# A change to a kernel

A Trainium2 kernel in raw Bass. Each change is traced through the code before it is run; then its result is given, and at the end why.

## The inputs

From the reference program:

~~~python
D_MODEL = 1024
BATCH = 1
SEQ = 1024
DEPTH = 1
HEAD_DIM = 64
N_HEADS = 8
N_KV_HEADS = 2
GQA_GROUP = N_HEADS // N_KV_HEADS
ATTN_WIDTH = N_HEADS * HEAD_DIM
KV_WIDTH = N_KV_HEADS * HEAD_DIM
POOL_WIDTH = D_MODEL // 2
POOL_WINDOWS = (2, 4, 8, 16)
N_POOL_GROUPS = len(POOL_WINDOWS)
POOL_GROUP_DIM = POOL_WIDTH // N_POOL_GROUPS
MAX_POOL_WINDOW = max(POOL_WINDOWS)
IN_WIDTH = ATTN_WIDTH + 2 * KV_WIDTH + POOL_WIDTH
MIX_WIDTH = ATTN_WIDTH + POOL_WIDTH
WINDOW = 128
BLOCK = 128
ROT_DIM = HEAD_DIM // 4
ROPE_THETA = 500000.0
D_FF = 4 * D_MODEL
N_MOD = 6
EPS = 1e-6
MAX_START = 1024
kernel_name = "hybrid_swa_sink_pool_adaln_block"
_drawn_inputs = setup_inputs
def setup_inputs(seed: int = 0) -> dict:
    key = jax.random.key(seed)
    ks = jax.random.split(key, 20)
    f32 = jnp.float32
    nrm = lambda k, shape, s: jax.random.normal(k, shape, f32) * s
    x = nrm(ks[0], (BATCH, SEQ, D_MODEL), 1.0)
    c = nrm(ks[1], (BATCH, D_MODEL), 1.0)
    start = jax.random.randint(ks[2], (BATCH, 1), 0, MAX_START, dtype=jnp.int32)
    positions = (start + jnp.arange(SEQ, dtype=jnp.int32)[None, :]).astype(jnp.int32)
    return {
        "x": x,
        "c": c,
        "positions": positions,
        "w_ada": nrm(ks[3], (DEPTH, D_MODEL, N_MOD * D_MODEL), 0.5 * D_MODEL ** -0.5),
        "b_ada": nrm(ks[4], (DEPTH, N_MOD * D_MODEL), 0.01),
        "norm1_g": 1.0 + nrm(ks[5], (DEPTH, D_MODEL), 0.05),
        "w_in": nrm(ks[6], (DEPTH, D_MODEL, IN_WIDTH), D_MODEL ** -0.5),
        "q_norm_g": 1.0 + nrm(ks[7], (DEPTH, HEAD_DIM), 0.05),
        "k_norm_g": 1.0 + nrm(ks[8], (DEPTH, HEAD_DIM), 0.05),
        "attn_sinks": nrm(ks[9], (DEPTH, N_HEADS), 0.5),
        "pool_w": nrm(ks[10], (DEPTH, N_POOL_GROUPS, POOL_GROUP_DIM, POOL_GROUP_DIM), POOL_GROUP_DIM ** -0.5),
        "pool_scale": 1.0 + nrm(ks[11], (DEPTH, POOL_WIDTH), 0.1),
        "w_o": nrm(ks[12], (DEPTH, MIX_WIDTH, D_MODEL), MIX_WIDTH ** -0.5),
        "norm2_g": 1.0 + nrm(ks[13], (DEPTH, D_MODEL), 0.05),
        "w_mlp_in": nrm(ks[14], (DEPTH, D_MODEL, D_FF), D_MODEL ** -0.5),
        "w_mlp_out": nrm(ks[15], (DEPTH, D_FF, D_MODEL), D_FF ** -0.5),
    }
def setup_inputs(seed=0):
    import zlib
    import numpy as np
    out = dict(_drawn_inputs(seed))
    spreads = {}
    factors = {'b_ada': 3.505,
     'norm1_g': 5.162,
     'q_norm_g': 8.0,
     'k_norm_g': 8.0,
     'attn_sinks': 200.0,
     'pool_scale': 2.726,
     'norm2_g': 7.256}
    for name, (base, spread) in spreads.items():
        noise = np.random.default_rng([zlib.crc32(name.encode()), seed]).standard_normal(out[name].shape)
        drawn = base * np.exp(spread * noise) if base else spread * noise
        out[name] = __import__('jax').numpy.asarray(drawn.astype(out[name].dtype))
    for name, factor in factors.items():
        out[name] = (out[name] * factor).astype(out[name].dtype)
    return out
~~~

## The kernel

This version passes the check below. Parts that the changes do not touch are left out, as marked.

~~~python
from contextlib import ExitStack
import concourse.bass as bass
import numpy as np
from concourse import mybir
P = 128
F32 = mybir.dt.float32
F32R = mybir.dt.float32r
BF16 = mybir.dt.bfloat16
I32 = mybir.dt.int32
ALU = mybir.AluOpType
ACT = mybir.ActivationFunctionType
AX_X = mybir.AxisListType.X
HEAD_DIM = 64
# ... lines 14 to 22 left out
SH1, SC1, G1, SH2, SC2, G2 = range(6)
# ... lines 24 to 33 left out
def build(nc, x, c, positions, w_ada, b_ada, norm1_g, w_in, q_norm_g, k_norm_g, attn_sinks,
          pool_w, pool_scale, w_o, norm2_g, w_mlp_in, w_mlp_out, out):
    S, D = x.shape[1], x.shape[2]
    IN = w_in.shape[2]
    FF = w_mlp_in.shape[2]
    NH = attn_sinks.shape[1]
    PW = pool_scale.shape[1]
    AW = NH * HEAD_DIM
    KVW = (IN - AW - PW) // 2
    NKV = KVW // HEAD_DIM
    G = NH // NKV
    NP = pool_w.shape[1]
    NT = S // P
    KD = D // P
    NBLK = FF // FB
    NK = KD // 2
# ... lines 50 to 52 left out
    QKV = AW + 2 * KVW
    SCALE = HEAD_DIM ** -0.5
# ... lines 55 to 62 left out
    with ExitStack() as ctx:
        def sem(name):
            return ctx.enter_context(nc.semaphore(name))
        def sb(name, shape, dt=F32):
            return ctx.enter_context(nc.sbuf_tensor(name, shape, dt))
        KB = 1024
        def over(name, shape, at, dt=F32):
            with ExitStack() as hold:
                if at:
                    hold.enter_context(nc.sbuf_tensor(name + "_below", [P, at // 4], F32))
                return hold.enter_context(nc.sbuf_tensor(name, shape, dt))
        ident = sb("ident", [P, P])
        ones = sb("ones", [P, P])
        small = sb("small", [P, 256])
        cols = sb("cols", [P, 72])
        a1, b1, a2, b2 = (small[:, 8 * j:8 * j + 8] for j in range(4))
        silu = small[:, 32:40]
        ctmp = small[:, 40:48]
# ... lines 81 to 86 left out
        sink = small[:, 100:108]
        nsink = small[:, 108:116]
# ... lines 89 to 95 left out
        AT_SLOTS, AT_RAW, AT_ACC, AT_R, AT_H, AT_TOP = 0, 32 * KB, 48 * KB, 52 * KB, 132 * KB, 196 * KB
        slots = over("slots", [P, NT, D], AT_SLOTS)
        raw = over("raw", [P, RING, 1024], AT_RAW)
        acc = over("acc", [P, D], AT_ACC)
        with ExitStack() as mix_ctx:
            mix_ctx.enter_context(nc.sbuf_tensor("below_mix", [P, AT_R // 4], F32))
            def mb(name, shape, dt=F32):
                return mix_ctx.enter_context(nc.sbuf_tensor(name, shape, dt))
            wih = mb("w_in_hi", [P, KD, IN], F32R)
            wil = mb("w_in_lo", [P, KD, IN], F32R)
            xh = mb("xh", [P, 2, D])
            hTh = mb("hT_hi", [P, KD, P], F32R)
# ... lines 108 to 118 left out
            poolw = mb("pool_w", [P, NP, P])
# ... lines 120 to 122 left out
            gqk = mb("gqk", [P, 2, HEAD_DIM])
# ... lines 124 to 139 left out
        TL = over("t_sums_lo", [P, 3, NK, HS], AT_SLOTS, F32R)
        TH = over("t_sums_hi", [P, 3, NK, HS], AT_R + 36 * KB, F32R)
# ... lines 142 to 159 left out
        psum = ctx.enter_context(nc.psum_tensor("psum", [P, 8, 512], F32))
        windows = psum[:, 1:3, 0:2 * BAND].rearrange("p b (g s) -> p b g s", s=BAND)
        def bank(j):
            return psum[:, j, :]
        def banks(j):
            return psum[:, j:j + 2, :].rearrange("p b n -> p (b n)")
# ... lines 166 to 168 left out
        stream += [("wqkv", k) for k in range(KD)]
# ... lines 170 to 176 left out
        place = {piece: n for n, piece in enumerate(stream)}
        assert EARLY % WIDE == RING and (len(stream) - EARLY) % RING == 0
# ... lines 179 to 184 stand in the diff
            if n < EARLY:
                return n % WIDE, n // WIDE + 1, n - WIDE
            m = n - EARLY
            return m % RING, EARLY_USE + m // RING + 1, n - RING
        def piece_at(n):
# ... lines 190 to 196 stand in the diff
        cols_ready = sem("cols_ready")
        exp_c = sem("exp_c")
# ... lines 199 to 201 left out
        poolw_ready = sem("poolw_ready")
        posf_ready = sem("posf_ready")
        mask_ready = sem("mask_ready")
        mod_summed = sem("mod_summed")
        job_summed = sem("job_summed")
        g1_in = sem("g1_in")
        mod_turned = sem("mod_turned")
        sc1_turned = sem("sc1_turned")
        mod_taken = sem("mod_taken")
        wu_hi, wu_lo = sem("wu_hi"), sem("wu_lo")
        wqkv_hi, wqkv_lo = sem("wqkv_hi"), sem("wqkv_lo")
        wo_hi = sem("wo_hi")
# ... lines 214 to 220 stand in the diff
        q_done, kv_done = sem("q_done"), sem("kv_done")
        q_squared, kv_squared, qk_sums, qk_root = sem("q_squared"), sem("kv_squared"), sem("qk_sums"), sem("qk_root")
# ... lines 223 to 273 left out
        DOWN = ("P1", "P6", "P2", "P7", "P5", "P4", "P3")
# ... lines 275 to 329 left out
        def op2_made(eng, n):
            if n in POOL_STEPS:
                eng.wait_ge(op2_lo_pool, POOL_STEPS.index(n) + 1)
            else:
                eng.wait_ge(op2_lo_dve, n + 1 - sum(m < n for m in POOL_STEPS))
        class Chain:
            def __init__(self, eng, s, base=0):
                self.eng, self.s, self.n, self.base = eng, s, 0, base
            def step(self, ins):
                ins.then_inc(self.s, 1)
                self.n += 1
            def wait(self):
                self.eng.wait_ge(self.s, self.base + self.n)
        def x2_part(i):
            return 0 if i < 4 else 1 if i < 7 else 2
        def landed(eng, piece):
            n = place[piece]
            buf, use, _ = buffer_of(n)
            eng.wait_ge(raw_in[buf], 16 * use)
            return piece_at(n)
        def wo_lo_made(eng, k):
            if k in WO_DVE:
                eng.wait_ge(wo_lo_dve, WO_DVE.index(k) + 1)
            else:
                eng.wait_ge(wo_lo_pool, WO_POOL.index(k) + 1)
        def freed(eng, n):
            before = buffer_of(n)[2]
# ... lines 357 to 364 stand in the diff
                eng.wait_ge(x2_ready, k + 1)
            elif kind == "wo":
                wo_lo_made(eng, k)
            else:
                eng.wait_ge({"wu": wu_lo, "wqkv": wqkv_lo}[kind], k + 1)
        def source(kind, k):
            if kind == "wu":
                return win[:, 2 * k:2 * k + 2, QKV:IN]
            if kind == "wqkv":
                return win[:, k, 0:QKV]
# ... lines 375 to 390 left out
        rows = pr[:, 0, :, :].rearrange("p h n -> p (h n)")[:, 0:P]
        posi = pr[:, 1, :, :].rearrange("p h n -> p (h n)")[:, 0:P].bitcast(I32)
        scale_row = pr[:, 1, :, :].rearrange("p h n -> p (h n)")[:, 512:1024]
        cin = small[:, 192:200]
        acc_sc = squares[:, :]
# ... lines 396 to 398 left out
        def _(sp):
            def load(n):
                kind, k = stream[n]
                freed(sp, n)
                sp.dma_start(target(kind, piece_at(n)), source(kind, k)).then_inc(raw_in[buffer_of(n)[0]], 16)
            def load_x(t):
                if t >= 2:
                    sp.wait_ge(h_lo, 2 * (t - 1))
                sp.dma_start(xh[:, t % 2, :], x_rows[t * P:(t + 1) * P, :]).then_inc(x_in[t % 2], 16)
            sp.dma_start(cin, c[0].rearrange("(p k) -> p k", k=KD)).then_inc(c_in, 16)
            first_job = place[("sh2", 0)]
            for n in range(first_job):
# ... lines 411 to 418 stand in the diff
                        load(first_job + 4 * t + j)
            def keep_x2(i):
                sp.wait_ge(x2_ready, i + 1)
                sp.dma_start(x2_scr[i], slots[:, i, :]).then_inc(x2_kept[x2_part(i)], 16)
            for n in range(place[("wo", 0)], len(stream)):
                kind, k = stream[n]
                if (kind, k) == ("wo", 4):
                    sp.wait_ge(kv_done, NT)
                    sp.dma_start(g1b[:, :], b_ada[:, G1 * D:G1 * D + D].to_broadcast([P, D])).then_inc(g1_in, 16)
# ... lines 428 to 543 left out
            sp.wait_ge(out_quad[2], 64)
        @block.scalar
# ... lines 546 to 560 stand in the diff
                    act.wait_ge(x_squared, t)
                nc.scalar.activation(junk, xh[:, t % 2, :], ACT.Square,
                                     accum_out=ssx[:, t:t + 1]).then_inc(x_squared, 1)
            def scale_x(t):
# ... lines 565 to 591 stand in the diff
                    act.wait_ge(pv_done, 2 * i + kv - 1)
                for blk in range(1 if i == 0 else 2):
                    nc.scalar.copy(pTh[:, kv, blk, :, :].rearrange("p h q -> p (h q)"), bank(4 + blk)).then_inc(pT_hi, 1)
            def shift_attn(i, kv):
# ... lines 596 to 598 left out
                for e in range(2):
                    ins = nc.scalar.copy(dst[64 * e:64 * e + 64, 2 * kv:2 * kv + 2, :],
                                         o[64 - 64 * e:128 - 64 * e, :, e, :])
                ins.then_inc(attn_shifted, 1)
            def exps(i, kv):
                act.wait_ge(max_ready, 2 * i + kv + 1)
                w = P if i == 0 else 2 * P
                for h in range(G):
                    hh = kv * G + h
                    nc.scalar.activation(pr[:, kv, h, 0:w], pr[:, kv, h, 0:w], ACT.Exp,
                                         bias=negm[:, hh:hh + 1], scale=SCALE, accum_out=den[:, hh:hh + 1])
                nc.scalar.activation(es[:, kv * G:kv * G + G], earg[:, kv * G:kv * G + G], ACT.Exp).then_inc(exped, 1)
            def hi_qk(i):
# ... lines 612 to 618 left out
                nc.scalar.copy(kT[:, :, 0, i % 2, :],
                               psum[:, 2, 0:NKV * P].rearrange("p (g n) -> p g n", g=NKV)).then_inc(qk_hi, 1)
            def keep_pout(i):
                act.wait_ge(pout_done, i + 1)
                nc.scalar.copy(slots[:, i, D - PW:D], bank(7)).then_inc(pout_kept, 1)
            def hi_wo(k):
                a = landed(act, ("wo", k))
                nc.scalar.copy(woh[:, k, :], a).then_inc(wo_hi, 1)
            def hi_mix(i, h):
# ... lines 628 to 633 left out
                nc.scalar.copy(mTh[:, 4 * h:4 * h + 4, :],
                               slots[:, i, 512 * h:512 * h + 512].rearrange("p (k n) -> p k n", n=P)).then_inc(mix_hi, 1)
            for t in range(NT):
# ... lines 637 to 639 left out
                if t >= 2:
                    act.wait_ge(band_done, t - 1)
# ... lines 642 to 654 stand in the diff
                    act.wait_ge(qk_sums, t)
                nc.scalar.activation(squares[:, 0:AW], bank(6), ACT.Square).then_inc(q_squared, 1)
# ... lines 657 to 659 left out
                nc.scalar.activation(squares[:, AW:AW + KVW], psum[:, 3, 0:KVW], ACT.Square).then_inc(kv_squared, 1)
                if t >= 4:
                    act.wait_ge(pv_done, 2 * (t - 2))
                nc.scalar.copy(vv[:, t % 4, :, 0, :],
                               psum[:, 3, KVW:2 * KVW].rearrange("p (g d) -> p g d", g=NKV)).then_inc(v_hi, 1)
                if t == NT - 1:
                    hi_mix(0, 0)
                if t >= 2:
# ... lines 668 to 674 stand in the diff
                act.wait_ge(x_squared, min(t + 2, NT))
                nc.scalar.copy(pooledT[:, :].rearrange("p (b g s) -> p b g s", b=2, s=P),
# ... lines 677 to 696 left out
            def scale_x2(i):
                act.wait_ge(x2_root, i + 1)
                nc.scalar.activation(hx[:, :], slots[:, i, :], ACT.Copy, scale=r2[:, i:i + 1]).then_inc(x2_scaled, 1)
# ... lines 700 to 702 left out
            def make_h2_half(i):
                act.wait_ge(x2_turned, 2 * i + 2)
                for j in range(4):
                    k = NK + j
                    ins = nc.scalar.activation(h2F[:, i, 1, k, :], x2T_bank(i, 1)[:, j * P:(j + 1) * P], ACT.Identity,
                                               bias=b2[:, k:k + 1], scale=a2[:, k:k + 1])
# ... lines 709 to 870 left out
            for b in range(HEAD, NBLK):
                last = b + 1 == NBLK
# ... lines 873 to 891 left out
            for n in range(5, STEPS):
                hi_step(n)
                if n == NBLK + 4:
                    for j in range(4):
                        act.wait_ge(tile_done, 4 * (NBLK - 1) + j + 1)
                        nc.scalar.copy(yR[:, j, :], bank(j)).then_inc(y_first, 1)
        @block.vector
        def _(dve):
            own_d = Chain(dve, own["dve"])
            v = nc.vector
            v.memset(ones[:, :], 1.0).then_inc(ident_made, 1)
            dve.wait_ge(exp_c, 1)
            own_d.step(v.tensor_scalar(ctmp, ctmp, 1.0, None, ALU.add))
# ... lines 905 to 912 stand in the diff
                    v.tensor_scalar(target_acc, a, silu[:, 0:1], None, ALU.mult).then_inc(done, 1)
                else:
                    v.scalar_tensor_tensor(out=target_acc, in0=a, scalar=silu[:, k:k + 1], in1=target_acc,
                                           op0=ALU.mult, op1=ALU.add).then_inc(done, 1)
            def angles():
# ... lines 918 to 924 left out
                own_d.wait()
                own_d.step(v.tensor_scalar(a1_, a0, float(1 / (2 * np.pi)), ROUND_MAGIC, ALU.mult, ALU.add))
                own_d.wait()
                own_d.step(v.tensor_scalar(a2_, a1_, -ROUND_MAGIC, None, ALU.add))
                own_d.wait()
                for part in (TWO_PI_1, TWO_PI_2, TWO_PI_3):
                    own_d.step(v.scalar_tensor_tensor(out=a0, in0=a2_, scalar=-part, in1=a0, op0=ALU.mult, op1=ALU.add))
                    own_d.wait()
                own_d.step(v.tensor_scalar(a0, a0, PI_LIMIT, -PI_LIMIT, ALU.min, ALU.max))
                own_d.wait()
                own_d.step(v.tensor_scalar(a3, a0, -1.0, None, ALU.mult))
                own_d.wait()
# ... lines 937 to 1004 stand in the diff
                    dve.wait_ge(pT_hi, p_blocks(i, kv, blk))
                    v.tensor_tensor(pTl[:, kv, blk, :, :].rearrange("p h q -> p (h q)"), bank(4 + blk),
                                    pTh[:, kv, blk, :, :].rearrange("p h q -> p (h q)").bitcast(F32),
                                    ALU.subtract).then_inc(pT_lo, 1)
            def add_attn(i, kv):
                dve.wait_ge(attn_shifted, 2 * i + kv + 1)
                o = attn_bank(i, kv).rearrange("p (m e q) -> p m e q", e=2, q=P)
                for e in range(2):
                    r = slice(64 * e, 64 * e + 64)
# ... lines 1014 to 1061 left out
            def add_carry(t):
                dve.wait_ge(pooled_kept, t + 1)
                c4 = carry[:, :, :].rearrange("p (b g) s -> p b g s", b=2)
                if t >= 1:
                    head = pooledT[:, :].rearrange("p (b g s) -> p b g s", b=2, s=P)[:, :, :, 0:MAX_WINDOW]
                    dve.wait_ge(carry_kept, t)
                    v.tensor_tensor(head, head, c4, ALU.add).then_inc(carry_added, 1)
                    dve.wait_ge(carry_added, t)
                v.tensor_copy(c4, windows[:, :, :, P:BAND]).then_inc(carry_kept, 1)
            def add_job_pieces(pieces):
                for n in pieces:
# ... lines 1073 to 1079 stand in the diff
            for t in range(NT):
                if t >= 2:
                    maxes(t - 2, 0)
# ... lines 1083 to 1089 stand in the diff
                    own_d.wait()
                    if t == 4:
                        own_d.step(v.scalar_tensor_tensor(out=a2, in0=a2, scalar=1.0, in1=cols[:, 56:64],
                                                          op0=ALU.add, op1=ALU.mult))
                        own_d.wait()
# ... lines 1095 to 1111 left out
                v.tensor_reduce(ssq, squares[:, 0:AW + KVW]
                                .rearrange("p (h d) -> p h d", d=HEAD_DIM), AX_X, ALU.add).then_inc(qk_sums, 1)
# ... lines 1114 to 1127 left out
                v.tensor_tensor(qkn[:, 0:NH, :], bank(6).rearrange("p (h d) -> p h d", d=HEAD_DIM),
                                bcast(rq[:, 0:NH], 2, HEAD_DIM), ALU.mult).then_inc(q_normed, 1)
# ... lines 1130 to 1142 left out
            def make_h2_half(i):
                dve.wait_ge(x2_turned, 2 * i + 1)
                for k in range(NK):
                    ins = v.tensor_scalar(h2F[:, i, 1, k, :], x2T_bank(i, 0)[:, k * P:(k + 1) * P],
                                          a2[:, k:k + 1], b2[:, k:k + 1], ALU.mult, ALU.add)
                ins.then_inc(h2_half[0], 1)
            def make_x2(i):
                dve.wait_ge(wo_used, 2 * i + 2)
                v.tensor_tensor(slots[:, i, :], banks(1 if i % 2 else 6), g1b[:, :], ALU.mult).then_inc(x2_gated, 1)
                a = landed(dve, ("x", i))
                dve.wait_ge(x2_gated, i + 1)
# ... lines 1154 to 1160 stand in the diff
                if k == 0:
                    v.tensor_scalar(acc[:, :], g2in[:, :], silu[:, 0:1], None, ALU.mult).then_inc(job_summed, 1)
                else:
# ... lines 1164 to 1170 stand in the diff
            maxes(NT - 2, 0)
            lo_wo(2)
# ... lines 1173 to 1176 left out
            lo_wo(4)
            lo_qk(NT - 1)
# ... lines 1179 to 1185 stand in the diff
            dve.wait_ge(mod_taken, 4)
            make_x2(0)
# ... lines 1188 to 1208 left out
            def sum_pair(j):
# ... lines 1210 to 1215 left out
                at = slice(j * P, (j + 1) * P)
# ... lines 1217 to 1368 left out
            def gather(n):
                name, first = DOWN[n], 4 * (n % 2)
# ... lines 1371 to 1408 left out
            for j in range(4):
                y_done("E", j)
                v.tensor_tensor(yU[:, j, :], yU[:, j, :], g2b[:, HS:D], ALU.mult).then_inc(y_mixed, 1)
# ... lines 1412 to 1414 left out
            for j in range(4):
                dve.wait_ge(tile_done, 4 * (STEPS - LAST) + LAST * (j + 1))
                y_done("Ex", j)
                v.tensor_tensor(yU[:, j, :], bank(j), yU[:, j, :], ALU.add).then_inc(y_mixed, 1)
        @block.gpsimd
        def _(pool):
# ... lines 1421 to 1423 left out
            own_p.wait()
            g.affine_select(out=ident[:, :], in_=ident[:, :], compare_op=ALU.not_equal, fill=1.0, base=0,
# ... lines 1426 to 1436 stand in the diff
                                       pattern=[[1, P]], channel_multiplier=-1))
            own_p.step(g.affine_select(out=mask[:, P:2 * P], in_=mask[:, P:2 * P], compare_op=ALU.is_ge, fill=MASKED, base=0,
                                       pattern=[[-1, P]], channel_multiplier=1))
            own_p.wait()
            g.tensor_copy(mask[:, 2 * P:3 * P], mask[:, 0:P]).then_inc(mask_ready, 1)
            def band_of(i, cut, base):
                w, n = POOL_WINDOWS[i], cut.shape[1]
                own_p.step(g.affine_select(out=cut, in_=cut, compare_op=ALU.is_ge, fill=0.0, base=base,
                                           pattern=[[1, n]], channel_multiplier=-1))
                own_p.wait()
                own_p.step(g.affine_select(out=cut, in_=cut, compare_op=ALU.is_ge, fill=0.0, base=w - 1 - base,
                                           pattern=[[-1, n]], channel_multiplier=1))
                own_p.wait()
# ... lines 1450 to 1454 left out
            own_p.wait()
            for i, w in enumerate(POOL_WINDOWS):
                for s in range(w - 1):
                    own_p.step(g.memset(band[:, i, s:s + 1], float(np.float32(1.0) / np.float32(s + 1))))
                own_p.wait()
                band_of(i, band[:, i, 0:P], 0)
                own_p.step(less_token(i, P))
                own_p.wait()
                own_p.step(g.memset(band[:, i, P:BAND], 1.0 / w))
                own_p.wait()
# ... lines 1465 to 1468 left out
            def normalise(i, kv):
                pool.wait_ge(den_ready, 2 * i + kv + 1)
                w = P if i == 0 else 2 * P
                r = slice(kv * G, kv * G + G)
                g.tensor_tensor(pr[:, kv, :, 0:w], pr[:, kv, :, 0:w], bcast(rden[:, r], 2, w), ALU.mult).then_inc(normed, 1)
            def root(dst, src, n, done):
                own_p.step(g.tensor_scalar(dst, src, 1.0 / n, EPS, ALU.mult, ALU.add))
                own_p.wait()
                g.tensor_tensor(dst, dst, mhalf[:, 0:dst.shape[1]], ALU.pow).then_inc(done, 1)
            def root_x(t):
# ... lines 1479 to 1486 stand in the diff
                                ALU.subtract).then_inc(wo_lo_pool, 1)
# ... lines 1488 to 1494 stand in the diff
                pool.wait_ge(qk_sums, t + 1)
                if t >= 1:
                    pool.wait_ge(k_normed, t)
                root(rq, ssq, HEAD_DIM, qk_root)
# ... lines 1499 to 1501 left out
                own_p.step(g.tensor_tensor(qkn[:, 0:NH, :], qkn[:, 0:NH, :], bcast(gqk[:, 0, :], 1, NH), ALU.mult))
                own_p.step(g.tensor_tensor(qkn[:, NH:NHD, :], qkn[:, NH:NHD, :], bcast(gqk[:, 1, :], 1, 2 * NKV), ALU.mult))
                own_p.wait()
# ... lines 1505 to 1510 left out
                own_p.wait()
                own_p.step(g.tensor_tensor(part[:, :, 0, :], rot[:, 0, :, 0, :], rot[:, 0, :, 1, :], ALU.subtract))
                g.tensor_tensor(part[:, :, 1, :], rot[:, 1, :, 0, :], rot[:, 1, :, 1, :], ALU.add).then_inc(qk_roped, 1)
                if t == 0:
                    pool.wait_ge(band_done, 1)
                    for i, w in enumerate(POOL_WINDOWS):
                        own_p.step(g.memset(band[:, i, 0:w], 1.0 / w))
                        own_p.wait()
# ... lines 1519 to 1597 left out
        def _(pe):
            mm = nc.tensor.matmul
# ... lines 1600 to 1605 left out
            def turn_x(t):
                pe.wait_ge(x_scaled, t + 1)
                for k in range(KD):
                    ins = tr(banks(6 if t == 0 else 1)[:, k * P:(k + 1) * P], xh[:, t % 2, k * P:(k + 1) * P])
                ins.then_inc(x_turned, 1)
            def keep_clock(n):
                for _ in range(n):
                    mm(psum[:, 5, 0:P], ident[:, :], ident[:, :], start=True, stop=True)
            def turn_sums(o, sums):
                for k in range(o.shape[1] // P):
                    ins = tr(o[:, k * P:(k + 1) * P], sums[:, k * P:(k + 1) * P])
                return ins
# ... lines 1618 to 1667 left out
            def pool_out(i):
                if i == 0:
                    pe.wait_ge(poolw_ready, 1)
# ... lines 1671 to 1681 left out
            def turn_qk(i):
                pe.wait_ge(qk_roped, i + 1)
                pe.wait_ge(carry_kept, i + 1)
                for m in range(NH // 2):
                    tr(bank(1)[:, m * P:(m + 1) * P], qkn[:, 2 * m:2 * m + 2, :].rearrange("p h d -> p (h d)"))
                for e in range(NKV):
                    ins = tr(psum[:, 2, e * P:(e + 1) * P], qkn[:, NH + 2 * e:NH + 2 * e + 2, :].rearrange("p h d -> p (h d)"))
                ins.then_inc(qk_turned, 1)
            def pool_windows(t):
                pe.wait_ge(u_kept, t + 1)
# ... lines 1692 to 1717 stand in the diff
                    pe.wait_ge(job_summed, 4 * t)
                    pe.wait_ge(carry_kept, t)
                    turn_sums(banks(1), acc).then_inc(mod_turned, 1)
                if t >= 2:
                    score(t - 2, 1)
                if t in (2, 4):
                    pe.wait_ge(mod_taken, t // 2 + 1)
# ... lines 1725 to 1728 left out
                project(bank(6), 0, AW, t).then_inc(q_done, 1)
# ... lines 1730 to 1737 left out
                project(psum[:, 3, 0:2 * KVW], AW, QKV, t).then_inc(kv_done, 1)
# ... lines 1739 to 1843 left out
            def up_product(b, name):
# ... lines 1845 to 1864 left out
                for k in range(NK):
                    if name in ("P5", "P6", "P4"):
                        x = {"P5": 0, "P6": 1, "P4": 2}[name]
                        h, l, to = TH[:, x, k, :], TL[:, x, k, :], bank(o)
                    else:
                        i, kk = {"P1": (0, k), "P2": (0, NK + k), "P3": (NK, NK + k), "P7": (NK, k)}[name]
                        h, l = h2T[:, i:i + 4, 0, kk, :], h2T[:, i:i + 4, 1, kk, :]
                        to = bank(o).rearrange("p (i s) -> p i s", s=P)
# ... lines 1873 to 1907 left out
            for b in range(HEAD, NBLK):
                for name in UP_NEXT:
                    up_product(b, name)
                    n = b - HEAD - KD - 1
                    if n in (0, 1) and name == "P6":
                        at = 3 if b % 2 else 7
# ... lines 1914 to 1916 left out
            def down_tile(n, j):
                name, p, f = step_name(n), n // NBLK, n % NBLK
                first = 4 * (p % 2)
# ... lines 1920 to 1933 left out
                cut = slice(j * P, (j + 1) * P)
# ... lines 1935 to 1958 left out
~~~

## The check

Each version is built for the chip and then run in the instruction-level simulator with its race detector on. The run must end, and the outputs must be finite and agree with the reference within bounds. A version can fail by a data race, a semaphore race, a deadlock, NaN or inf, wrong values, a read of memory that it has not written, or a refusal by the build. The simulator fills memory that was never written with NaN and refuses most reads of bytes that still belong to an earlier tile.

## Change 1, to the kernel above

~~~diff
--- before.py
+++ after.py
@@ -179,6 +179,7 @@
         EARLY_USE = EARLY // WIDE + 1
         MLP_USE = EARLY_USE + (len(stream) - 4 - EARLY) // RING
         WO_POOL, WO_DVE = (0, 5, 6), (1, 2, 3, 4, 7)
+        SC1_DVE = 6
         adaln_jobs = ("sh2", "sc2", "g1", "g2")
         mod_of = {"sh1": SH1, "sc1": SC1, "g1": G1, "sh2": SH2, "sc2": SC2, "g2": G2}
         def buffer_of(n):
@@ -190,7 +191,9 @@
             s = buffer_of(n)[0]
             return raw[:, s, :] if s < RING else slots[:, s - RING, :]
         raw_in = [sem(f"raw_in{s}") for s in range(WIDE)]
-        c_in, params_in = sem("c_in"), sem("params_in")
+        c_in, rows_in, params_in = sem("c_in"), sem("rows_in"), sem("params_in")
+        silu_ready = sem("silu_ready")
+        sh1_used, sc1_used = sem("sh1_used"), sem("sc1_used")
         x_in = [sem("x_in0"), sem("x_in1")]
         ident_made = sem("ident_made")
         rows_turned = sem("rows_turned")
@@ -214,7 +217,8 @@
         wo_lo_pool, wo_lo_dve = sem("wo_lo_pool"), sem("wo_lo_dve")
         x_squared, x_root, x_scaled = sem("x_squared"), sem("x_root"), sem("x_scaled")
         x_turned = sem("x_turned")
-        h_made, h_hi, h_lo = sem("h_made"), sem("h_hi"), sem("h_lo")
+        a1_ready = sem("a1_ready")
+        h_half, h_hi, h_lo = [sem("h_half0"), sem("h_half1")], sem("h_hi"), sem("h_lo")
         u_done, u_kept = sem("u_done"), sem("u_kept")
         band_done, pooled_kept, pout_done, pout_kept = sem("band_done"), sem("pooled_kept"), sem("pout_done"), sem("pout_kept")
         carry_added, carry_kept = sem("carry_added"), sem("carry_kept")
@@ -357,8 +361,14 @@
             if before < 0:
                 return
             kind, k = stream[before]
-            if kind in ("sh1", "sc1"):
-                eng.wait_ge(mod_summed, k + 1 + (KD if kind == "sc1" else 0) + (kind == "sc1" and k == KD - 1))
+            if kind == "sh1":
+                eng.wait_ge(sh1_used, k + 1)
+            elif kind == "sc1" and k < SC1_DVE:
+                eng.wait_ge(mod_summed, k + 1)
+            elif kind == "sc1" and k < KD - 1:
+                eng.wait_ge(sc1_used, k + 1 - SC1_DVE)
+            elif kind == "sc1":
+                eng.wait_ge(sc1_turned, 2)
             elif kind in adaln_jobs:
                 eng.wait_ge(job_summed, KD * adaln_jobs.index(kind) + k + 1)
             elif kind == "x":
@@ -411,8 +421,15 @@
                 load(n)
                 if n == 7:
                     load_x(0)
+                if n == place[("wqkv", 3)]:
+                    load_x(1)
+            sp.dma_start(scale_row, pool_scale.to_broadcast([P, PW])).then_inc(params_in, 16)
+            sp.dma_start(poolw[:, :, :], pool_w[0].rearrange("g c d -> c g d")).then_inc(params_in, 16)
+            sp.dma_start(gqk[:, 0, :], q_norm_g.to_broadcast([P, HEAD_DIM])).then_inc(params_in, 16)
+            sp.dma_start(gqk[:, 1, :], k_norm_g.to_broadcast([P, HEAD_DIM])).then_inc(params_in, 16)
+            sp.dma_start(sink, attn_sinks.to_broadcast([P, NH])).then_inc(params_in, 16)
             for t in range(NT):
-                if t + 1 < NT:
+                if 1 <= t and t + 1 < NT:
                     load_x(t + 1)
                 if t < 6:
                     for j in range(4):
@@ -546,15 +563,10 @@
         def _(act):
             act.wait_ge(c_in, 16)
             nc.scalar.activation(ctmp, cin, ACT.Exp, scale=-1.0).then_inc(exp_c, 1)
-            act.dma_start(rows[0:48, :], b_ada[0].rearrange("(j p) -> j p", p=P)).then_inc(params_in, 16)
-            act.dma_start(rows[48:56, :], norm1_g[0].rearrange("(j p) -> j p", p=P)).then_inc(params_in, 16)
-            act.dma_start(rows[56:64, :], norm2_g[0].rearrange("(j p) -> j p", p=P)).then_inc(params_in, 16)
-            act.dma_start(posi[64:72, :], positions[0].rearrange("(j p) -> j p", p=P)).then_inc(params_in, 16)
-            act.dma_start(scale_row, pool_scale.to_broadcast([P, PW])).then_inc(params_in, 16)
-            act.dma_start(poolw[:, :, :], pool_w[0].rearrange("g c d -> c g d")).then_inc(params_in, 16)
-            act.dma_start(gqk[:, 0, :], q_norm_g.to_broadcast([P, HEAD_DIM])).then_inc(params_in, 16)
-            act.dma_start(gqk[:, 1, :], k_norm_g.to_broadcast([P, HEAD_DIM])).then_inc(params_in, 16)
-            act.dma_start(sink, attn_sinks.to_broadcast([P, NH])).then_inc(params_in, 16)
+            act.dma_start(rows[0:48, :], b_ada[0].rearrange("(j p) -> j p", p=P)).then_inc(rows_in, 16)
+            act.dma_start(rows[48:56, :], norm1_g[0].rearrange("(j p) -> j p", p=P)).then_inc(rows_in, 16)
+            act.dma_start(rows[56:64, :], norm2_g[0].rearrange("(j p) -> j p", p=P)).then_inc(rows_in, 16)
+            act.dma_start(posi[64:72, :], positions[0].rearrange("(j p) -> j p", p=P)).then_inc(rows_in, 16)
             def square_x(t):
                 act.wait_ge(x_in[t % 2], 16 * (t // 2 + 1))
                 if t >= 1:
@@ -565,27 +577,41 @@
                 act.wait_ge(x_root, t + 1)
                 nc.scalar.activation(xh[:, t % 2, :], xh[:, t % 2, :], ACT.Copy,
                                      scale=rx[:, t:t + 1]).then_inc(x_scaled, 1)
-            def hi_h(t):
+            def make_h_half():
+                act.wait_ge(a1_ready, 2)
+                act.wait_ge(x_turned, 1)
+                for k in range(NK, KD):
+                    ins = nc.scalar.activation(xh[:, 0, k * P:(k + 1) * P], banks(6)[:, k * P:(k + 1) * P],
+                                               ACT.Identity, bias=b1[:, k:k + 1], scale=a1[:, k:k + 1])
+                ins.then_inc(h_half[1], 1)
+            def hi_h(t, h):
                 if t >= 1:
                     act.wait_ge(kv_done, t)
-                for h in range(2):
-                    if t == 0 and h == 1:
-                        hi_wu(3)
-                    act.wait_ge(h_made, 2 * t + h + 1)
-                    nc.scalar.copy(hTh[:, 4 * h:4 * h + 4, :], xh[:, t % 2, 512 * h:512 * h + 512]
-                                   .rearrange("p (k n) -> p k n", n=P)).then_inc(h_hi, 1)
+                act.wait_ge(h_half[h], t + 1)
+                nc.scalar.copy(hTh[:, 4 * h:4 * h + 4, :], xh[:, t % 2, 512 * h:512 * h + 512]
+                               .rearrange("p (k n) -> p k n", n=P)).then_inc(h_hi, 1)
             def hi_wu(j):
                 a = landed(act, ("wu", j))
                 nc.scalar.copy(wih[:, 2 * j:2 * j + 2, QKV:IN], a.rearrange("p (k n) -> p k n", k=2)).then_inc(wu_hi, 1)
+            def hi_wqkv(k):
+                a = landed(act, ("wqkv", k))
+                nc.scalar.copy(wih[:, k, 0:QKV], a[:, 0:QKV]).then_inc(wqkv_hi, 1)
             square_x(0)
             scale_x(0)
             hi_wu(0)
+            make_h_half()
+            hi_h(0, 0)
             hi_wu(1)
+            hi_h(0, 1)
             hi_wu(2)
-            hi_h(0)
-            for k in range(KD):
-                a = landed(act, ("wqkv", k))
-                nc.scalar.copy(wih[:, k, 0:QKV], a[:, 0:QKV]).then_inc(wqkv_hi, 1)
+            hi_wu(3)
+            for k in range(5):
+                hi_wqkv(k)
+            square_x(1)
+            hi_wqkv(5)
+            hi_wqkv(6)
+            scale_x(1)
+            hi_wqkv(7)
             def hi_pT(i, kv):
                 act.wait_ge(p_turned, 2 * i + kv + 1)
                 if i >= 1:
@@ -642,13 +668,13 @@
                 nc.scalar.copy(usb[:, t % 2, :], bank(0)).then_inc(u_kept, 1)
                 if t >= 1:
                     keep_pout(t - 1)
-                if t + 1 < NT:
+                if 1 <= t and t + 1 < NT:
                     square_x(t + 1)
                 if t >= 1:
                     hi_qk(t - 1)
                 if t >= 2:
                     exps(t - 2, 1)
-                if t + 1 < NT:
+                if 1 <= t and t + 1 < NT:
                     scale_x(t + 1)
                 act.wait_ge(q_done, t + 1)
                 if t >= 1:
@@ -668,7 +694,8 @@
                     hi_pT(t - 2, 1)
                     shift_attn(t - 2, 0)
                 if t + 1 < NT:
-                    hi_h(t + 1)
+                    hi_h(t + 1, 0)
+                    hi_h(t + 1, 1)
                 else:
                     hi_wo(0)
                 act.wait_ge(band_done, t + 1)
@@ -905,8 +932,8 @@
             own_d.wait()
             own_d.step(v.reciprocal(ctmp, ctmp))
             own_d.wait()
-            own_d.step(v.tensor_tensor(silu, cin, ctmp, ALU.mult))
-            own_d.wait()
+            v.tensor_tensor(silu, cin, ctmp, ALU.mult).then_inc(silu_ready, 1)
+            dve.wait_ge(silu_ready, 1)
             def add_piece(target_acc, piece, k, done):
                 a = landed(dve, piece)
                 if k == 0:
@@ -937,68 +964,67 @@
                 own_d.step(v.tensor_tensor(a3, a3, a0, ALU.max))
                 own_d.wait()
                 v.tensor_scalar(a1_, a3, -1.0, float(np.pi / 2), ALU.mult, ALU.add).then_inc(angles_ready, 1)
-            for n in range(2 * KD):
-                if n >= 1:
-                    dve.wait_ge(mod_summed, n)
-                if n < KD:
-                    add_piece(acc[:, :], ("sh1", n), n, mod_summed)
-                elif n < 2 * KD - 1:
-                    add_piece(acc_sc, ("sc1", n - KD), n - KD, mod_summed)
-                else:
-                    a = landed(dve, ("sc1", KD - 1))
-                    for h in range(2):
-                        cut = slice(512 * h, 512 * h + 512)
-                        v.scalar_tensor_tensor(out=acc_sc[:, cut], in0=a[:, cut], scalar=silu[:, KD - 1:KD],
-                                               in1=acc_sc[:, cut], op0=ALU.mult, op1=ALU.add).then_inc(mod_summed, 1)
-                if n == KD:
-                    dve.wait_ge(params_in, 16 * 9)
-                    v.tensor_copy(rows[64:72, :], posi[64:72, :]).then_inc(posf_ready, 1)
-                    own_d.step(v.tensor_scalar(nsink, sink, -1.0, None, ALU.mult))
-                    v.tensor_tensor(poolw[:, :, :].rearrange("p g d -> p (g d)"),
-                                    poolw[:, :, :].rearrange("p g d -> p (g d)"), scale_row, ALU.mult).then_inc(poolw_ready, 1)
-                if n == KD + 2:
+            dve.wait_ge(rows_in, 16 * 4)
+            v.tensor_copy(rows[64:72, :], posi[64:72, :]).then_inc(posf_ready, 1)
+            for k in range(SC1_DVE):
+                if k >= 1:
+                    dve.wait_ge(mod_summed, k)
+                add_piece(acc_sc, ("sc1", k), k, mod_summed)
+                if k == SC1_DVE - 2:
                     dve.wait_ge(rows_turned, 1)
                     v.tensor_copy(cols[:, :], psum[:, 4, 0:72]).then_inc(cols_ready, 1)
-                if n == 2 * KD - 4:
-                    dve.wait_ge(cols_ready, 1)
-                    dve.wait_ge(mod_turned, 1)
-                    v.tensor_reduce(b1, banks(0).rearrange("p (k n) -> p k n", n=P), AX_X, ALU.add).then_inc(mod_taken, 1)
-                    dve.wait_ge(mod_taken, 1)
-                    own_d.step(v.tensor_tensor(b1, b1, cols[:, 8 * SH1:8 * SH1 + 8], ALU.add))
+            dve.wait_ge(cols_ready, 1)
+            dve.wait_ge(sh1_used, KD)
+            v.tensor_tensor(b1.rearrange("p (h k) -> p h k", h=2), psum[:, 0:2, 0:4],
+                            cols[:, 8 * SH1:8 * SH1 + 8].rearrange("p (h k) -> p h k", h=2), ALU.add).then_inc(mod_taken, 1)
             def scale_1(h):
                 c4 = slice(4 * h, 4 * h + 4)
                 dve.wait_ge(sc1_turned, h + 1)
-                own_d.step(v.tensor_reduce(a1[:, c4], bank(2 + h).rearrange("p (k n) -> p k n", n=P), AX_X, ALU.add))
-                own_d.wait()
-                own_d.step(v.tensor_tensor(a1[:, c4], a1[:, c4],
+                own_d.step(v.tensor_tensor(a1[:, c4], psum[:, 2 + h, 0:4],
                                            cols[:, 8 * SC1 + 4 * h:8 * SC1 + 4 * h + 4], ALU.add))
                 own_d.wait()
-                own_d.step(v.scalar_tensor_tensor(out=a1[:, c4], in0=a1[:, c4], scalar=1.0,
-                                                  in1=cols[:, 48 + 4 * h:52 + 4 * h], op0=ALU.add, op1=ALU.mult))
-                own_d.wait()
+                v.scalar_tensor_tensor(out=a1[:, c4], in0=a1[:, c4], scalar=1.0, in1=cols[:, 48 + 4 * h:52 + 4 * h],
+                                       op0=ALU.add, op1=ALU.mult).then_inc(a1_ready, 1)
             def make_h(t, h):
                 if h == 0:
                     dve.wait_ge(x_turned, t + 1)
+                if t == 0:
+                    dve.wait_ge(a1_ready, 1)
+                    dve.wait_ge(mod_taken, 1)
                 for k in range(4 * h, 4 * h + 4):
                     ins = v.tensor_scalar(xh[:, t % 2, k * P:(k + 1) * P], banks(6 if t == 0 else 1)[:, k * P:(k + 1) * P],
                                           a1[:, k:k + 1], b1[:, k:k + 1], ALU.mult, ALU.add)
-                ins.then_inc(h_made, 1)
+                ins.then_inc(h_half[h], 1)
             def lo_h(t, h):
                 dve.wait_ge(h_hi, 2 * t + h + 1)
                 v.tensor_tensor(hTl[:, 4 * h:4 * h + 4, :],
                                 xh[:, t % 2, 512 * h:512 * h + 512].rearrange("p (k n) -> p k n", n=P),
                                 hTh[:, 4 * h:4 * h + 4, :].bitcast(F32), ALU.subtract).then_inc(h_lo, 1)
-            scale_1(0)
-            make_h(0, 0)
-            scale_1(1)
-            lo_h(0, 0)
-            make_h(0, 1)
-            lo_h(0, 1)
-            for k in range(KD):
+            def lo_wu(j):
+                a = landed(dve, ("wu", j))
+                dve.wait_ge(wu_hi, j + 1)
+                v.tensor_tensor(wil[:, 2 * j:2 * j + 2, QKV:IN], a.rearrange("p (k n) -> p k n", k=2),
+                                wih[:, 2 * j:2 * j + 2, QKV:IN].bitcast(F32), ALU.subtract).then_inc(wu_lo, 1)
+            def lo_wqkv(k):
                 a = landed(dve, ("wqkv", k))
                 dve.wait_ge(wqkv_hi, k + 1)
                 v.tensor_tensor(wil[:, k, 0:QKV], a[:, 0:QKV], wih[:, k, 0:QKV].bitcast(F32), ALU.subtract).then_inc(wqkv_lo, 1)
+            scale_1(0)
+            scale_1(1)
+            make_h(0, 0)
+            lo_wu(0)
+            lo_h(0, 0)
+            lo_wu(1)
+            lo_h(0, 1)
+            lo_wu(2)
+            lo_wu(3)
+            for k in range(KD):
+                lo_wqkv(k)
             angles()
+            dve.wait_ge(params_in, 16 * 5)
+            own_d.step(v.tensor_scalar(nsink, sink, -1.0, None, ALU.mult))
+            v.tensor_tensor(poolw[:, :, :].rearrange("p g d -> p (g d)"),
+                            poolw[:, :, :].rearrange("p g d -> p (g d)"), scale_row, ALU.mult).then_inc(poolw_ready, 1)
             def lo_pT(i, kv):
                 nb = 1 if i == 0 else 2
                 for blk in range(nb):
@@ -1073,7 +1099,7 @@
                     if n >= 1:
                         dve.wait_ge(job_summed, n)
                     if n in (8, 16):
-                        dve.wait_ge(mod_turned, n // 8 + 1)
+                        dve.wait_ge(mod_turned, n // 8)
                     add_piece(acc[:, :], (adaln_jobs[n // 8], n % 8), n % 8, job_summed)
             early_pieces = ([], range(2, 5), range(7, 8), range(10, 12), range(14, 16), range(18, 20), range(22, 24), [])
             late_pieces = (range(0, 2), range(5, 7), range(8, 10), range(12, 14), range(16, 18), range(20, 22), [], [])
@@ -1083,7 +1109,7 @@
                 add_job_pieces(early_pieces[t])
                 if t in (2, 4):
                     dst, m = (b2, SH2) if t == 2 else (a2, SC2)
-                    dve.wait_ge(mod_turned, t // 2 + 1)
+                    dve.wait_ge(mod_turned, t // 2)
                     v.tensor_reduce(dst, banks(1).rearrange("p (k n) -> p k n", n=P), AX_X, ALU.add).then_inc(mod_taken, 1)
                     dve.wait_ge(mod_taken, t // 2 + 1)
                     own_d.step(v.tensor_tensor(dst, dst, cols[:, 8 * m:8 * m + 8], ALU.add))
@@ -1154,7 +1180,7 @@
                 v.tensor_tensor(slots[:, i, :], slots[:, i, :], a, ALU.add).then_inc(x2_ready, 1)
             def add_g2(k):
                 if k == 0:
-                    dve.wait_ge(mod_turned, 4)
+                    dve.wait_ge(mod_turned, 3)
                 else:
                     dve.wait_ge(job_summed, 24 + k)
                 dve.wait_ge(g2_in, 16 * (k + 1))
@@ -1164,7 +1190,7 @@
                     v.scalar_tensor_tensor(out=acc[:, :], in0=g2in[:, :], scalar=silu[:, k:k + 1], in1=acc[:, :],
                                            op0=ALU.mult, op1=ALU.add).then_inc(job_summed, 1)
             def keep_g2(n, at):
-                dve.wait_ge(mod_turned, 5 + n)
+                dve.wait_ge(mod_turned, 4 + n)
                 dve.wait_ge(g2_in, 16 * (KD + 1))
                 v.tensor_tensor(g2b[:, HS * n:HS * n + HS], bank(at), g2in[:, HS * n:HS * n + HS],
                                 ALU.add).then_inc(mod_taken, 1)
@@ -1179,7 +1205,7 @@
             dens(NT - 2, 1)
             lo_pT(NT - 2, 0)
             lo_wo(7)
-            dve.wait_ge(mod_turned, 4)
+            dve.wait_ge(mod_turned, 3)
             dve.wait_ge(g1_in, 16)
             v.tensor_tensor(g1b[:, :], banks(1), g1b[:, :], ALU.add).then_inc(mod_taken, 1)
             lo_mix(1, 0)
@@ -1426,11 +1452,6 @@
                             pattern=[[-1, P]], channel_multiplier=1).then_inc(ident_made, 1)
             own_p.step(g.memset(mhalf, -0.5))
             pool.wait_ge(ident_made, 2)
-            def lo_wu(j):
-                a = landed(pool, ("wu", j))
-                pool.wait_ge(wu_hi, j + 1)
-                g.tensor_tensor(wil[:, 2 * j:2 * j + 2, QKV:IN], a.rearrange("p (k n) -> p k n", k=2),
-                                wih[:, 2 * j:2 * j + 2, QKV:IN].bitcast(F32), ALU.subtract).then_inc(wu_lo, 1)
             own_p.step(g.memset(mask[:, 0:2 * P], 0.0))
             own_p.wait()
             own_p.step(g.affine_select(out=mask[:, 0:P], in_=mask[:, 0:P], compare_op=ALU.is_gt, fill=MASKED, base=0,
@@ -1479,8 +1500,7 @@
                 pool.wait_ge(x_squared, t + 1)
                 root(rx[:, t:t + 1], ssx[:, t:t + 1], D, x_root)
             root_x(0)
-            for j in range(KD // 2):
-                lo_wu(j)
+            root_x(1)
             def lo_wo(k):
                 pool.wait_ge(wo_hi, k + 1)
                 g.tensor_tensor(wol[:, k, :], piece_at(place[("wo", k)]), woh[:, k, :].bitcast(F32),
@@ -1488,7 +1508,7 @@
             for t in range(NT):
                 if t >= 2:
                     normalise(t - 2, 0)
-                if t + 1 < NT:
+                if 1 <= t and t + 1 < NT:
                     root_x(t + 1)
                 if t >= 2:
                     normalise(t - 2, 1)
@@ -1692,26 +1712,42 @@
                 if t < 2:
                     pe.wait_ge(consts_made, t + 1)
                 if t + 1 < NT:
-                    pe.wait_ge(h_made, 2 * (t + 2))
+                    for h in range(2):
+                        pe.wait_ge(h_half[h], t + 2)
                 else:
                     pe.wait_ge(qk_lo, t)
                 for j in range(NP):
                     ins = mm(windows[:, j // 2, j % 2, :], usb[:, t % 2, j * P:(j + 1) * P], band[:, j, :],
                              start=True, stop=True)
                 ins.then_inc(band_done, 1)
+            def column_sum(at, n, a, by, first, last):
+                to = psum[:, at + n // 4, n % 4:n % 4 + 1]
+                return mm(to, a[:, n * P:(n + 1) * P], by, start=first and n % 4 == 0, stop=last, skip_group_check=True)
             pe.wait_ge(ident_made, 2)
-            turn_x(0)
-            pe.wait_ge(params_in, 16 * 9)
+            pe.wait_ge(silu_ready, 1)
+            for k in range(KD):
+                a = landed(pe, ("sh1", k))
+                for n in range(KD):
+                    ins = column_sum(0, n, a, silu[:, k:k + 1], k == 0, k == KD - 1)
+                ins.then_inc(sh1_used, 1)
             pe.wait_ge(posf_ready, 1)
             tr(psum[:, 4, 0:72], rows[0:72, :], 72).then_inc(rows_turned, 1)
-            pe.wait_ge(mod_summed, KD)
-            turn_sums(banks(0), acc).then_inc(mod_turned, 1)
-            pe.wait_ge(mod_summed, 2 * KD - 3)
+            turn_x(0)
+            pe.wait_ge(mod_summed, SC1_DVE - 3)
             keep_clock(10)
+            a = landed(pe, ("sc1", SC1_DVE))
+            for n in range(KD):
+                ins = column_sum(2, n, a, silu[:, SC1_DVE:SC1_DVE + 1], True, False)
+            ins.then_inc(sc1_used, 1)
+            pe.wait_ge(mod_summed, SC1_DVE)
+            for n in range(KD):
+                column_sum(2, n, acc_sc, ones[:, 0:1], False, False)
+            a = landed(pe, ("sc1", KD - 1))
             for h in range(2):
-                pe.wait_ge(mod_summed, 2 * KD + h)
-                turn_sums(bank(2 + h), acc_sc[:, 512 * h:512 * h + 512]).then_inc(sc1_turned, 1)
-            keep_clock(14)
+                for n in range(4 * h, 4 * h + 4):
+                    ins = column_sum(2, n, a, silu[:, KD - 1:KD], False, True)
+                ins.then_inc(sc1_turned, 1)
+            keep_clock(8)
             for t in range(NT):
                 project_u(t)
                 if t in (2, 4):
~~~

### Trace

1. Hunks in order.
- `SC1_DVE = 6`; new semaphores `rows_in`, `silu_ready`, `sh1_used`, `sc1_used`, `a1_ready`; `h_made` split into `h_half[0..1]`.
- `freed`: sh1 by `sh1_used`, sc1 0..5 by `mod_summed`, sc1 6 by `sc1_used`, sc1 7 by `sc1_turned` 2.
- SP: `load_x(1)` early; five parameter DMAs moved from ACT onto `params_in`.
- ACT: four row DMAs on `rows_in`; `make_h_half` (bank 7 into `xh[:,0,512:1024]`); `hi_h(t,h)`; `square_x(1)`, `scale_x(1)` hoisted.
- DVE: six sc1 pieces only; `b1`, `a1` read from `psum[:,0:4,0:4]`; `lo_wu` taken from Pool; parameter work moved after `angles()`; `mod_turned` waits lowered by 1.
- Pool: `root_x(1)` hoisted.
- PE: `column_sum` into banks 0..3; `turn_x(0)` moved later; `h_half` waits.

2. `mod_turned` and `mod_taken`. The first `turn_sums(banks(0), acc).then_inc(mod_turned, 1)` is removed. The first increment now comes at t=2 (`job_summed >= 8`), the second at t=4. DVE waits `t // 2` = 1, 2; `n // 8` = 1, 2; `add_g2(0)` and g1 wait 3; `keep_g2` waits 4, 5. Each is the old value less one. `mod_taken` still gets its first increment from the `b1` instruction, so 2 at t=2, 3 at t=4 and 4 at g1 match `t // 2 + 1` and `wait_ge(mod_taken, 4)`. Further `mod_turned` waits in left-out PE lines cannot be checked.

3. sh1 sums. `column_sum(0, n, ...)` writes `psum[:, n//4, n%4]`: bank 0 columns 0..3, bank 1 columns 0..3. `start` is true only at k=0, n=0 and n=4. The Trainium skill, "PSUM — Partial Sum Buffer", gives this idiom: the flag on the first matmul in the bank only, disjoint columns, later groups overwrite where bits are clear. All outputs span 128 partitions, so all four quadrants are cleared. For k=1..7 the columns accumulate. The value is `a[:, nP:(n+1)P].T @ silu[:, k]`, the partition sum that the old transpose plus reduce gave, column n for output block n. `b1` viewed as h=2, k=4 matches index 4h+k. Operands are fp32 in SBUF with N=1; whether the build accepts one moving column, the Trainium skill does not say beyond timing small N.

4. sc1 sums in banks 2, 3. Piece 6 starts (n=0, 4), then `acc_sc` against `ones[:, 0:1]`, then piece 7. `keep_clock` sits in bank 5, `tr` in banks 4, 6, 7, so no start flag touches banks 2, 3 in between. `acc_sc` is complete at `pe.wait_ge(mod_summed, SC1_DVE)` = 6, six increments for k=0..5. `ones` is covered by `ident_made >= 2`, whose first increment is the memset. `silu` is covered by `pe.wait_ge(silu_ready, 1)`. `scale_1(0)` reads bank 2 after `sc1_turned >= 1` while PE writes bank 3: different banks.

5. `freed`. sh1 k is read only by PE, last matmul increments `sh1_used`; matmuls complete in program order. sc1 6 gives `sc1_used >= 6+1-6 = 1`. sc1 7 gives `sc1_turned >= 2`. wu is released by `wu_lo`, now from DVE, which waits `wu_hi >= j+1`, so ACT's read is also behind it. None is early.

6. `rows`, `cols`. DVE waits `rows_in >= 64`, the full count of four DMAs, then increments `posf_ready`; PE's `tr` of `rows[0:72]` waits on it. DVE reads bank 4 after `rows_turned`; PE then works in banks 6, 7, 5, 2, 3. `b1` waits `cols_ready` and `sh1_used >= 8`. It has one PSUM input.

7. `h_half` counts. Tile 0: DVE `make_h(0,0)` gives `h_half[0]=1`, ACT `make_h_half` gives `h_half[1]=1`. Later tiles: DVE increments both, so each reads t+1 after tile t. DVE's second increment of `h_half[1]` comes after `lo_h(0,1)`, which waits `h_hi >= 2`, after ACT's own `h_half[1] >= 1` wait; the two sources are ordered. `pool_windows(0)` waits 2 on both, `pool_windows(6)` waits 8, the final count. Left-out calls of `make_h` use the same function.

8. Is `b1` ordered before ACT reads it? ACT waits `a1_ready >= 2` and `x_turned >= 1`, not `mod_taken`. The `b1` write is a DVE instruction issued before `scale_1(0)`. Each `scale_1` steps `own_d` and waits on it, and the second `a1_ready` increment is four DVE instructions later. The skill states the DVE queue is strict FIFO and that one intervening DVE op removes a stale read. Completion of the later `a1_ready` instruction therefore places `b1` behind it on the machine; no semaphore carries `b1` directly, and this is the thinnest edge. `make_h(0,0)` waits `a1_ready >= 1` and `mod_taken >= 1` for its own scalars `a1[:,0:4]`, `b1`.

9. Banks 6, 7 for tile 0. DVE reads k=0..3, bank 6; ACT reads k=4..7, bank 7; no shared bank. Both write halves of `xh[:,0]` after `x_turned >= 1`, when PE's reads are complete. Later PE writes to banks 6, 7 follow projections that consume `hTh`/`hTl` of tile 0; those waits are left out, and `h_hi` counts (2 per tile, h order kept) are unchanged. Bank 0 is rewritten by `project_u(0)` behind the same chain, which passes `mod_taken >= 1` in `make_h(0,0)`.

10. Hoisted x(1). `load_x(1)` fills `xh[:,1]`, first use, no wait needed. `square_x(1)` waits `x_in[1] >= 16`, `x_squared >= 1`. `root_x(1)` waits `x_squared >= 2`; `scale_x(1)` waits `x_root >= 2`. The SP wait chain before `load_x(1)` needs only sh1, sc1, wu or early wqkv releases; ACT does `hi_wu(0..3)`, `hi_wqkv(0..4)` before `square_x(1)`, and DVE's `lo_wu`, `lo_wqkv` follow them. Pool's constants precede `root_x(0)`. Where `junk` lives is left out; its second write has moved earlier, past `make_h_half`, whose `a1_ready` chain is behind PE's read of `acc_sc`.

11. Deadlock at the start. PE: sh1 0..7, rows, `turn_x(0)` (needs `x_scaled`, from `load_x(0)` after n=7), `mod_summed >= 3`, sc1 6, `mod_summed >= 6`, sc1 7. DVE needs `rows_turned` at k=4, which PE issues before any `mod_summed` wait. ACT `hi_wu(0)` precedes `make_h_half`; wu 0 landing needs at most releases of sh1/sc1 pieces, independent of what ACT issues from `hi_wu(0)` on. The stream order and `WIDE` are left out; if wu pieces precede sc1 with a narrow ring a cycle could form, which the printed lines do not show.

12. Parameters. `params_in >= 80` is the full count of five. `sink`, `poolw`, `scale_row` are read by DVE after that wait. `scale_row` lies in `pr[:,1]` columns 512:1024, disjoint from `posi` columns 0:128; `pr` is next written by DVE-side attention work, behind its wait on `scored`. `gqk` is read by Pool in the t loop after `qk_sums >= 1`, incremented by DVE in its t loop, after the `params_in` wait in DVE's order. Any left-out wait of `16 * 9` on `params_in` would hang; the lines around Pool's `gqk` use are left out. `nsink` is stepped on `own_d`, as before its move, and first used at `maxes` for t=2.

13. Weighing. No printed line gives a certain fault. The riskiest access is ACT's read of `b1` in `make_h_half`, closed by `act.wait_ge(a1_ready, 2)` through DVE's in-order queue; next come the single-column matmuls at build and the unseen waits. The forecast is a pass, with a data race on `b1` as the likeliest alternative.

Verdict before the run: it passes the check (chance of passing: 66 in 100).

### Result

The version passed the check.

## Why change 1 passed

A near version failed with a data race:

~~~text
PsumBankConflict: PSUM bank conflict (core 0): DVE READ(psum) and the earlier PE WRITE(psum) both use PSUM bank 2, partitions 0-31, and nothing orders them: the earlier instruction is PE instruction #107 and engine DVE is only synchronized with PE instructions through #103.
Prior Instruction I-5615 :  PE Matmult out=[dt.float32@psum_set+1031:[[4096, 128], [1, 1]]] in=[dt.float32@small_set+39:[[256, 128], [1, 1]], dt.float32@raw_set+3968:[[4096, 128], [1, 128]]] start_tensor_calc=False stop_tensor_calc=True tile_size=(128, 128) tile_position=(0, 0)  update:S[sc1_turned]++1
[cut]
~~~

From that version to this one (the hunks that bear on the fault; one other is left out):

~~~diff
--- before.py
+++ after.py
@@ -976,9 +976,10 @@
             dve.wait_ge(cols_ready, 1)
             dve.wait_ge(sh1_used, KD)
-            v.tensor_tensor(b1, psum[:, 1, 0:KD], cols[:, 8 * SH1:8 * SH1 + 8], ALU.add).then_inc(mod_taken, 1)
+            v.tensor_tensor(b1.rearrange("p (h k) -> p h k", h=2), psum[:, 0:2, 0:4],
+                            cols[:, 8 * SH1:8 * SH1 + 8].rearrange("p (h k) -> p h k", h=2), ALU.add).then_inc(mod_taken, 1)
             def scale_1(h):
                 c4 = slice(4 * h, 4 * h + 4)
                 dve.wait_ge(sc1_turned, h + 1)
-                own_d.step(v.tensor_tensor(a1[:, c4], psum[:, 2, c4],
+                own_d.step(v.tensor_tensor(a1[:, c4], psum[:, 2 + h, 0:4],
                                            cols[:, 8 * SC1 + 4 * h:8 * SC1 + 4 * h + 4], ALU.add))
                 own_d.wait()
@@ -1720,8 +1721,7 @@
                              start=True, stop=True)
                 ins.then_inc(band_done, 1)
-            def column_sum(to, n, a, by, first, last):
-                return mm(to[:, n:n + 1], a[:, n * P:(n + 1) * P], by, start=first and n == 0, stop=last,
-                          skip_group_check=True)
-            shift, scale = psum[:, 1, 0:KD], psum[:, 2, 0:KD]
+            def column_sum(at, n, a, by, first, last):
+                to = psum[:, at + n // 4, n % 4:n % 4 + 1]
+                return mm(to, a[:, n * P:(n + 1) * P], by, start=first and n % 4 == 0, stop=last, skip_group_check=True)
             pe.wait_ge(ident_made, 2)
             pe.wait_ge(silu_ready, 1)
@@ -1738,13 +1738,13 @@
             a = landed(pe, ("sc1", SC1_DVE))
             for n in range(KD):
-                ins = column_sum(scale, n, a, silu[:, SC1_DVE:SC1_DVE + 1], True, False)
+                ins = column_sum(2, n, a, silu[:, SC1_DVE:SC1_DVE + 1], True, False)
             ins.then_inc(sc1_used, 1)
             pe.wait_ge(mod_summed, SC1_DVE)
             for n in range(KD):
-                column_sum(scale, n, acc_sc, ones[:, 0:1], False, False)
+                column_sum(2, n, acc_sc, ones[:, 0:1], False, False)
             a = landed(pe, ("sc1", KD - 1))
             for h in range(2):
                 for n in range(4 * h, 4 * h + 4):
-                    ins = column_sum(scale, n, a, silu[:, KD - 1:KD], False, True)
+                    ins = column_sum(2, n, a, silu[:, KD - 1:KD], False, True)
                 ins.then_inc(sc1_turned, 1)
             keep_clock(8)
~~~

The easiest break is the early read of the sc1 sums. `scale_1(0)` waits only for `dve.wait_ge(sc1_turned, h + 1)`, value 1, and at that point PE still has four matmuls to run, n = 4..7.

The rule comes from the Trainium skill, "PSUM — Partial Sum Buffer": a TensorE write and a VectorE read in one bank and quadrant collide even on disjoint columns. The line that keeps the version right is `to = psum[:, at + n // 4, n % 4:n % 4 + 1]`. With `at` = 2 it puts n = 0..3 in bank 2 and n = 4..7 in bank 3. DVE reads `psum[:, 2 + h, 0:4]`, a bank whose last write carries the awaited increment. `start=first and n % 4 == 0` gives each bank one clearing matmul.

The near version kept all eight columns in `psum[:, 2, 0:KD]`. Its message names the write: offset 1031 = 2·512 + 7, bank 2, column 7; `small_set+39` is `silu[:, 7]`; it updates `sc1_turned`. DVE was synchronized through #103, four PE instructions before #107, which fits the first increment. The message is cut before it names the read; the only printed DVE read of bank 2 ahead of the wait for the second increment is `psum[:, 2, c4]` in `scale_1(0)`. By that page a chip would raise a collision error when the two overlap (not run).

The trace in hindsight. The forecast was right. Step 4 decided it: "reads bank 2 after `sc1_turned >= 1` while PE writes bank 3", the very place where the near version failed, though step 13 ranked the `b1` read as riskier. One label in step 7 is off: the increment of `h_half[1]` that follows `lo_h(0,1)` is the semaphore's second but DVE's first, since ACT makes the one for tile 0; the ordering argued there holds.

The result settles, for the build and the simulator, the single-column matmuls, ACT's read of `b1` behind `a1_ready >= 2`, and the absence of a start-up cycle or a stale `16 * 9` wait; the chip is not run. Steps 2, 7, 9, 10, 11 and 12 rested partly on left-out lines: further PE waits, the calls of `make_h`, the place of `junk`, the stream order and Pool's waits before `gqk`.

To carry over. Where one engine reads part of a PSUM result on an early semaphore value while PE still writes the rest, work out the bank of each part from its index: disjoint columns of one bank and quadrant collide, so parts that share a quadrant need separate banks, and where the columns of a bank accumulate in turn, as here, one start flag for each bank and quadrant, or a VectorE memset to 0 first and no start flag.
